# A change to a kernel

A Trainium2 kernel in raw Bass. Each change is traced through the code before it is run; then its result is given, and at the end why.

## The inputs

From the reference program:

~~~python
D_MODEL = 1024
BATCH = 1
SEQ = 2048
DEPTH = 1
N_MIXERS = 2
N_DIFF_LAYERS = (DEPTH + N_MIXERS - 1) // N_MIXERS
N_RET_LAYERS = DEPTH // N_MIXERS
DIFF_HEADS = 8
DIFF_HEAD_DIM = D_MODEL // DIFF_HEADS // 2
DIFF_V_DIM = 2 * DIFF_HEAD_DIM
Q_BLOCK = 128
NUM_BUCKETS = 32
MAX_EXACT = NUM_BUCKETS // 2
MAX_DISTANCE = 128
RET_HEADS = 4
RET_QK_DIM = D_MODEL
RET_HEAD_DK = RET_QK_DIM // RET_HEADS
RET_V_DIM = 2 * D_MODEL
RET_HEAD_DV = RET_V_DIM // RET_HEADS
RET_CHUNK = 128
RET_IN_DIM = 2 * RET_QK_DIM + 2 * RET_V_DIM
N_GROUPS = 4
EXPERTS_PER_GROUP = 8
N_EXPERTS = N_GROUPS * EXPERTS_PER_GROUP
TOP_K_INNER = 2
EXPERT_FF = D_MODEL // 2
ROW_BLOCK = 128
RMS_EPS = 1e-6
SUBLN_EPS = 1e-5
kernel_name = "hybrid_diffattn_retnet_hmoe"
_drawn_inputs = setup_inputs
def setup_inputs(seed: int = 0) -> dict:
    key = jax.random.key(seed)
    ks = jax.random.split(key, 20)
    def nrm(k, shape, scale):
        return jax.random.normal(k, shape, jnp.float32) * scale
    return {
        "x": nrm(ks[0], (BATCH, SEQ, D_MODEL), 1.0),
        "rel_bias_table": nrm(ks[1], (NUM_BUCKETS, DIFF_HEADS), 0.2),
        "norm_mix": 1.0 + nrm(ks[2], (DEPTH, D_MODEL), 0.01),
        "norm_ffn": 1.0 + nrm(ks[3], (DEPTH, D_MODEL), 0.01),
        "norm_final": 1.0 + nrm(ks[4], (D_MODEL,), 0.01),
        "diff_w_in": nrm(ks[5], (N_DIFF_LAYERS, D_MODEL, 3 * D_MODEL), D_MODEL ** -0.5),
        "diff_lambda_qk": nrm(ks[6], (N_DIFF_LAYERS, 4, DIFF_HEAD_DIM), 0.1),
        "diff_subln": 1.0 + nrm(ks[7], (N_DIFF_LAYERS, DIFF_V_DIM), 0.01),
        "diff_w_out": nrm(ks[8], (N_DIFF_LAYERS, D_MODEL, D_MODEL), D_MODEL ** -0.5),
        "ret_w_in": nrm(ks[9], (N_RET_LAYERS, D_MODEL, RET_IN_DIM), D_MODEL ** -0.5),
        "ret_w_out": nrm(ks[10], (N_RET_LAYERS, RET_V_DIM, D_MODEL), RET_V_DIM ** -0.5),
        "moe_w_group": nrm(ks[11], (DEPTH, D_MODEL, N_GROUPS), D_MODEL ** -0.5),
        "moe_b_group": nrm(ks[12], (DEPTH, N_GROUPS), 0.01),
        "moe_w_expert": nrm(ks[13], (DEPTH, D_MODEL, N_EXPERTS), D_MODEL ** -0.5),
        "moe_b_expert": nrm(ks[14], (DEPTH, N_EXPERTS), 0.01),
        "moe_w_gate": nrm(ks[15], (DEPTH, N_EXPERTS, D_MODEL, EXPERT_FF), D_MODEL ** -0.5),
        "moe_w_up": nrm(ks[16], (DEPTH, N_EXPERTS, D_MODEL, EXPERT_FF), D_MODEL ** -0.5),
        "moe_w_down": nrm(ks[17], (DEPTH, N_EXPERTS, EXPERT_FF, D_MODEL), EXPERT_FF ** -0.5),
    }
def setup_inputs(seed=0):
    import zlib
    import numpy as np
    out = dict(_drawn_inputs(seed))
    spreads = {}
    factors = {'norm_mix': 3.012,
     'norm_ffn': 3.744,
     'norm_final': 5.755,
     'diff_subln': 3.761,
     'moe_b_group': 7.57,
     'moe_b_expert': 4.816}
    for name, (base, spread) in spreads.items():
        noise = np.random.default_rng([zlib.crc32(name.encode()), seed]).standard_normal(out[name].shape)
        drawn = base * np.exp(spread * noise) if base else spread * noise
        out[name] = jnp.asarray(drawn.astype(out[name].dtype))
    for name, factor in factors.items():
        out[name] = (out[name] * factor).astype(out[name].dtype)
    return out
~~~

## The kernel

This version passes the check below. Parts that the changes do not touch are left out, as marked.

~~~python
from contextlib import ExitStack
import concourse.bass as bass
from concourse import mybir
F32 = mybir.dt.float32
F32R = mybir.dt.float32r
I32 = mybir.dt.int32
U32 = mybir.dt.uint32
ALU = mybir.AluOpType
ACT = mybir.ActivationFunctionType
AX = mybir.AxisListType
P = 128
SEQ = 2048
D = 1024
TILES = SEQ // P
KC = D // P
# ... lines 16 to 21 left out
def gate(eng, sem, value, passed):
    eng.wait_ge(sem, value)
    eng.sem_inc(passed, 1)
def project(nc, io, keep, scratch, sem):
    GROUPS = SEQ // 512
    WB = 256
    QKB = 2 * D // WB
    VB = D // WB
    BLOCKS = QKB + VB
    x_rows = io["x"].rearrange("o (t p) d -> (o t) p d", p=P)
    w_rows = io["diff_w_in"].rearrange("o (c p) n -> p (o c) n", p=P)
    with ExitStack() as ctx:
        def sb(name, shape, dt=F32):
# ... lines 35 to 44 stand in the diff
        unskewed = xt[:, 2:4, :].rearrange("p a d -> p (a d)")
        onehot, z = sb("onehot", [32, 2 * P]), sb("z", [HEADS, 3 * P])
        table, z0, flip = sb("table", [32, HEADS]), sb("z0", [HEADS, 1]), sb("flip", [P, P])
        sumsq = sb("sumsq", [P, 2, 4])
        root = sb("root", [P, 2, 4])
        rstd = sb("rstd", [P, 2, 4])
        eps = sb("eps", [P, 1])
        ps = ctx.enter_context(nc.psum_tensor("ps1", [P, 8, 512], F32))
        ident = keep["ident"]
        s = lambda name: sem("a_" + name)
# ... lines 55 to 61 left out
        k0_in = sem("b_k_in0")
        passed = sem("passed")
        ident_set = keep["ident_set"]
        block = ctx.enter_context(nc.Block())
# ... lines 66 to 70 left out
        def x_tile(g, i):
            return (xt if g % 2 == 0 else stage.bitcast(F32))[:, i, :]
# ... lines 73 to 75 left out
        def _(sp):
            sp.dma_start(table[:, :], io["rel_bias_table"]).then_inc(tab_in, 16)
            sp.dma_start(onehot[:, :], io["bucket_of_distance"][:, 0:2 * P]).then_inc(tab_in, 16)
            sp.dma_start(g_row[:, :], io["norm_mix"].to_broadcast([P, D])).then_inc(g_in, 16)
            for g in range(GROUPS):
                if g == 2:
                    sp.wait_ge(z_set, 3)
                    sp.dma_start(scratch["z"], z[:, :]).then_inc(moved, 16)
# ... lines 84 to 89 left out
            zt = scratch["z"]
            sp.dma_start(skewed.rearrange("p (h c) -> p h c", h=HEADS),
                         bass.AP(tensor=zt.tensor, offset=0, ap=[[1, P], [3 * P, HEADS], [1, 2 * P]])).then_inc(tab_in, 16)
            sp.wait_ge(z_set, 7)
            sp.dma_start(scratch["near"].rearrange("h p c -> p h c"),
                         unskewed.rearrange("p (h c) -> p h c", h=HEADS)).then_inc(moved, 16)
            with sp.Fori(0, QKB) as b:
                for n in range(8):
                    sp.wait_ge(out_lo, b * 8 + (BANKS + n + 1))
                    dst = scratch["qk"][bass.ds(b * 2 + n // 4, 1)].rearrange("o h p t -> p (o h) t")
                    sp.dma_start(dst[:, :, (n % 4) * 512:(n % 4) * 512 + 512],
                                 stage[:, n % 4, :].bitcast(F32).rearrange("p (h t) -> p h t", h=2)).then_inc(stored[n % 4], 16)
# ... lines 102 to 104 left out
            for hl in range(2):
                sp.dma_start(k0[hl * HALF:(hl + 1) * HALF].bitcast(F32),
                             scratch["qk"][HEADS, hl].rearrange("(m d) t -> d m t", m=2)).then_inc(k0_in, 16)
            with sp.Fori(0, VB) as b:
                for n in range(TILES):
                    sp.wait_ge(out_lo, b * TILES + (BANKS + QK_FILLS + n + 1))
                    dst = scratch["v"][bass.ds(b * 2, 2), n].rearrange("h p e -> p h e")
                    sp.dma_start(dst, stage[:, n % 4, 0:WB].bitcast(F32).rearrange("p (h e) -> p h e", h=2)
# ... lines 113 to 116 left out
        def _(pool):
# ... lines 118 to 126 left out
            with pool.Fori(0, BLOCKS) as b:
                gate(pool, w_split, b + 1, passed)
                pool.dma_start(w_raw[:, :, :], w_rows[:, :, bass.ds(b * WB, WB)]).then_inc(w_in, 16)
        @block.scalar
        def _(act):
# ... lines 132 to 147 left out
            for t in range(TILES):
                act.wait_ge(turned, t + 1 + TURNED0)
                nc.scalar.activation(hnT_hi[:, :, t * P:(t + 1) * P], turned_tile(t), ACT.Copy).then_inc(hn_hi, 1)
                if t + MEASURED < TILES:
                    measure(t + MEASURED)
            def take(fill, n, slot_uses, dst, src):
                act.wait_ge(filled, fill + 1)
                act.wait_ge(stored[n % 4], slot_uses + 1)
                nc.scalar.activation(dst, src, ACT.Copy).then_inc(out_hi, 1)
            with act.Fori(0, QKB) as b:
                for n in range(8):
                    take(b * 8 + n + 1, n, b * 32 + 16 * (n // 4), stage[:, n % 4, 0:512], ps[:, n, :])
            act.wait_ge(out_lo, BANKS + QK_FILLS)
            with act.Fori(0, VB) as b:
                for n in range(TILES):
                    act.wait_ge(filled, b * TILES + (QK_FILLS + n + 2))
                    act.wait_ge(stored[n % 4], b * 64 + (QKB * 32 + 16 * (n // 4) + 1))
                    nc.scalar.activation(stage[:, n % 4, 0:WB].bitcast(F32), ps[:, n % 8, 0:WB], ACT.Copy).then_inc(out_lo, 1)
        @block.vector
        def _(dve):
# ... lines 168 to 189 left out
            def split(b, slot, freed=None):
                dve.wait_ge(w_in, b * 16 + 16)
                if freed is not None:
                    dve.wait_ge(filled, freed + 1)
                nc.vector.tensor_copy(w_hi[:, slot], w_raw[:, :, :]).then_inc(w_hi_set, 1)
                dve.wait_ge(w_hi_set, b + 1)
                nc.vector.tensor_tensor(w_lo[:, slot], w_raw[:, :, :], w_hi[:, slot].bitcast(F32),
# ... lines 197 to 212 left out
            with dve.Fori(0, QKB // 2) as b2:
                for half in range(2):
                    split(b2 * 2 + half + 1, 1 - half, b2 * 16 + half * 8)
                    for n in range(8):
                        take(b2 * 16 + half * 8 + n + 1, stage[:, n % 4, 512:1024], stage[:, n % 4, 0:512], ps[:, n, :])
# ... lines 218 to 221 left out
        def _(pe):
# ... lines 223 to 227 left out
            for t in range(TILES):
# ... lines 229 to 233 left out
                for c in range(KC):
# ... lines 235 to 246 left out
            with pe.Fori(0, QKB // 2) as b2:
                for half in range(2):
                    pe.wait_ge(w_split, b2 * 2 + (half + 2))
                    for n in range(8):
                        if half == 0 and n == 2:
                            pe.wait_ge(z_set, 7)
                        pe.wait_ge(out_lo, b2 * 16 + (half * 8 + n + 1))
# ... lines 254 to 260 left out
            with pe.Fori(0, VB // 2) as b2:
                for half in range(2):
                    pe.wait_ge(w_split, b2 * 2 + (QKB + half + 2))
                    for n in range(TILES):
                        pe.wait_ge(out_lo, b2 * (2 * TILES) + (QK_FILLS + half * TILES + n + 1))
# ... lines 266 to 272 left out
def attend(nc, io, keep, scratch, sem):
# ... lines 274 to 297 left out
    BEGIN, END = -LEAD // 4, NU + 8
    slots, c, scored_cost, turned_cost = {}, 0, 0.0, 4 * BEGIN
# ... lines 300 to 304 left out
        slots[n] = range(start, c)
        turned_cost += tiles(n) if 0 <= n < NU else 4
    slot_of = {c: n for n, cs in slots.items() for c in cs}
    def ring(capacity):
        at, live, offsets, frees, freed = 0, [], [], [], -1
        for r, (g, i) in enumerate(rows):
# ... lines 311 to 313 left out
            while any(o < at + w and at < o + n for _, o, n in live):
                freed = live.pop(0)[0]
# ... lines 316 to 342 left out
    with ExitStack() as ctx:
        def sb(name, shape, dt=F32):
            return ctx.enter_context(nc.sbuf_tensor(name, shape, dt))
# ... lines 346 to 350 left out
        p1_ring = keep["p1_ring"]
# ... lines 352 to 368 left out
        s = lambda name: sem("b_" + name)
# ... lines 370 to 377 left out
        passed = sem("passed")
# ... lines 379 to 381 left out
        def p1(r, k0, k1):
            return p1_ring[:, p1_at[r] + k0:p1_at[r] + k1]
        def load_k(eng, h):
            for hl in range(2):
                eng.dma_start(k_st[h % 2][hl * HALF:(hl + 1) * HALF].bitcast(F32),
                              scratch["qk"][HEADS + h, hl].rearrange("(m d) t -> d m t", m=2)).then_inc(k_in[h % 2], 16)
        def load_near(eng, h):
            eng.dma_start(near[:, h % 2, :], scratch["near"][h]).then_inc(k_in[h % 2], 16)
        def load_v(eng, h):
            eng.dma_start(v_st[:, h % 2], scratch["v"][h].rearrange("t p e -> p t e")).then_inc(v_in[h % 2], 16)
# ... lines 392 to 399 left out
        def _(sp):
# ... lines 401 to 409 left out
            for n in range(BEGIN, END):
# ... lines 411 to 432 left out
                if n == NU:
                    gate(sp, mixed, NR, passed)
                    sp.dma_start(keep["wo_raw"], io["diff_w_out"].rearrange("o (c p) n -> p (o c) n", p=P)
                                 [:, 0:KC // 2]).then_inc(wo_in, 16)
            sp.wait_ge(nil_out, 16 * (BLOCKS_MAX - EXPERTS))
# ... lines 438 to 440 left out
        def _(pool):
            pool.memset(nil[:, :], 0.0).then_inc(nil_set, 1)
            for r, (g, i) in enumerate(rows):
                w = (i + 1) * P
                pool.wait_ge(coefed, r + 1)
                pool.tensor_scalar(p1(r, 0, w), p1(r, 0, w), coef[:, r % 8, :], 0.0, ALU.mult, ALU.add).then_inc(scaled, 1)
                pool.wait_ge(scaled, r + 1)
                pool.tensor_tensor(p0(r, 0, w), p0(r, 0, w), p1(r, 0, w), ALU.add).then_inc(mixed, 1)
        @block.scalar
        def _(act):
# ... lines 451 to 455 left out
            for n in range(BEGIN, END):
                if 0 <= n < NU:
# ... lines 458 to 461 left out
                    nc.scalar.activation(aT[:, n % A_RING, a0 * P:], ps_t[:, turn_of["T", n] % 2, a0 * P:],
                                         ACT.Copy).then_inc(t_out, 1)
                for g in range(NG):
                    if last_unit[g] + V_LAG == n:
# ... lines 466 to 468 left out
                        nc.scalar.activation(oT[:, :], ps_o[:, g % 2, :], ACT.Copy).then_inc(oT_set, 1)
# ... lines 470 to 547 left out
        def _(pe):
# ... lines 549 to 602 left out
            for n in range(BEGIN, END):
                for c in slots[n]:
# ... lines 605 to 612 left out
EXPERTS = 32
GROUPS_E = 4
PER_GROUP = EXPERTS // GROUPS_E
FF = 512
FC = FF // P
ROUTES = GROUPS_E + EXPERTS
SLOTS = EXPERTS * SEQ + P
BLOCKS_MAX = 2 * SEQ // P + EXPERTS
COLS = 7
GS, DS = 4, 2
GC, DC = KC // GS, FC // DS
def expert_rows(w, e, j, n):
    r = w.rearrange("o e (c p) n -> p (o e) c n", p=P)
    return r[:, bass.ds(e, 1), j * n:(j + 1) * n, :].rearrange("p o c n -> p (o c) n")
def load_gate_up(sp, io, raw, gu_in, e, j):
    sp.dma_start(raw[:, j, :, 0, :], expert_rows(io["moe_w_gate"], e, j, GC)).then_inc(gu_in[j], 16)
    sp.dma_start(raw[:, j, :, 1, :], expert_rows(io["moe_w_up"], e, j, GC)).then_inc(gu_in[j], 16)
def mix_and_route(nc, io, keep, scratch, sem):
    with ExitStack() as ctx:
        def sb(name, shape, dt=F32):
            return ctx.enter_context(nc.sbuf_tensor(name, shape, dt))
        wo_raw = (keep["wo_raw"], sb("wo_raw_rest", [P, KC // 2, D]))
        wo_hi = sb("wo_hi", [P, KC, D], F32R)
        wo_lo = sb("wo_lo", [P, KC, D], F32R)
# ... lines 637 to 645 left out
        w_r = sb("w_r", [P, KC, ROUTES])
# ... lines 647 to 653 left out
        le = sb("le", [P, EXPERTS])
# ... lines 655 to 657 left out
        em = sb("em", [P, EXPERTS])
# ... lines 659 to 662 left out
        own = sb("own", [P, 2, 2, EXPERTS])
        both = sb("both", [P, 2, EXPERTS])
        before = sb("before", [P, EXPERTS])
        rank = sb("rank", [P, 2, 2])
        junk = sb("junk", [P, 2, EXPERTS])
        slot_f, slot = sb("slot_f", [P, 2]), sb("slot", [P, 2, 2], I32)
        tok_f, tok = sb("tok_f", [P, 1]), sb("tok", [P, 2], I32)
        iota_e, iota_ef = sb("iota_e", [P, EXPERTS], I32), sb("iota_ef", [P, EXPERTS])
# ... lines 671 to 673 left out
        cnt_i, nb_i = sb("cnt_i", [P, EXPERTS], I32), sb("nb_i", [P, EXPERTS], I32)
        nb, upto = sb("nb", [P, EXPERTS]), sb("upto", [P, EXPERTS])
        one_e = sb("one_e", [P, EXPERTS])
        cmp = sb("cmp", [P, EXPERTS])
        tabf, tabi = sb("tabf", [P, COLS]), sb("tabi", [P, COLS], I32)
        ps_a = ctx.enter_context(nc.psum_tensor("ps_a", [P, D], F32))
        ps_b = ctx.enter_context(nc.psum_tensor("ps_b", [P, D], F32))
        ps_c = ctx.enter_context(nc.psum_tensor("ps_c", [P, D], F32))
        ps_d = ctx.enter_context(nc.psum_tensor("ps_d", [P, 512], F32))
        ps_e = ctx.enter_context(nc.psum_tensor("ps_e", [P, 512], F32))
        ident, start, kept, e_all, rank_all = (keep[k] for k in ("ident", "start", "kept", "e_all", "rank_all"))
        s = lambda name: sem("c_" + name)
        wo_in = (sem("b_wo_in"), s("wo_in"))
# ... lines 687 to 697 left out
        freed, counted, tabled, tab_set = s("freed"), s("counted"), s("tabled"), s("tab_set")
        gu_in = [sem(f"d_gu_in{j}") for j in range(GS)]
        passed = sem("passed")
        block = ctx.enter_context(nc.Block())
        x_rows = io["x"].rearrange("o (t p) d -> (o t) p d", p=P)
# ... lines 703 to 705 left out
        def steps(eng, step, after_first=None, before_loop=None):
            for n in range(DEEP):
                step(n, n % 2, n)
                if n == 0 and after_first:
                    after_first()
            if before_loop:
                before_loop()
            pairs = (TILES - 1 - DEEP) // 2
            with eng.Fori(0, pairs) as it:
                for j in range(2):
                    step(it * 2 + (DEEP + j), (DEEP + j) % 2, DEEP)
            for n in range(DEEP + 2 * pairs, TILES + DEEP):
                step(n, n % 2, n)
# ... lines 719 to 722 left out
        def tile_of(dram, t):
            return dram.rearrange("(t p) d -> t p d", p=P)[bass.ds(t, 1)].rearrange("o p d -> (o p) d")
        @block.sync
        def _(sp):
            sp.dma_start(o_t[:, 0, :], tile_of(scratch["o"], 0)).then_inc(o_in[0], 16)
            sp.dma_start(sub_g[:, :], io["diff_subln"].rearrange("o p -> p o")).then_inc(gain_in, 16)
            sp.dma_start(wo_raw[1][:, :, :], io["diff_w_out"].rearrange("o (c p) n -> p (o c) n", p=P)[:, KC // 2:]
                         ).then_inc(wo_in[1], 16)
            sp.dma_start(g2_row[:, :], io["norm_ffn"].to_broadcast([P, D])).then_inc(const_in, 16)
            sp.dma_start(w_r[:, :, 0:GROUPS_E], io["moe_w_group"].rearrange("o (c p) n -> p (o c) n", p=P)).then_inc(const_in, 16)
            sp.dma_start(w_r[:, :, GROUPS_E:], io["moe_w_expert"].rearrange("o (c p) n -> p (o c) n", p=P)).then_inc(const_in, 16)
            sp.dma_start(b_r[:, 0:GROUPS_E], io["moe_b_group"].to_broadcast([P, GROUPS_E])).then_inc(const_in, 16)
            sp.dma_start(b_r[:, GROUPS_E:], io["moe_b_expert"].to_broadcast([P, EXPERTS])).then_inc(const_in, 16)
            def step(n, par, at):
                if has(at, -1):
                    gate(sp, turned, n + TURNED0, passed)
                    sp.dma_start(o_t[:, 1 - par, :], tile_of(scratch["o"], n + 1)).then_inc(o_in[1 - par], 16)
                if has(at, 2):
                    t = n - 2
                    gate(sp, h2_set, t + 1, passed)
                    sp.dma_start(tile_of(scratch["x2"], t), x2[:, par, :]).then_inc(x2_out[par], 16)
                    sp.dma_start(tile_of(scratch["h2"], t), h2[:, par, :]).then_inc(h2_out[par], 16)
# ... lines 745 to 751 stand in the diff
            sp.wait_ge(tab_set, 1)
            sp.dma_start(scratch["tab"], tabi[:, :]).then_inc(tab_set, 16)
            sp.wait_ge(tab_set, 17)
        @block.gpsimd
        def _(pool):
# ... lines 757 to 763 left out
            pool.iota(iota_e[:, :], pattern=[[1, EXPERTS]], base=0, channel_multiplier=0).then_inc(made, 1)
# ... lines 765 to 768 left out
            pool.dma_start(scratch["slots"].rearrange("(p n) o -> p (n o)", p=P), zeros[:, :]).then_inc(zeroed, 16)
            pool.wait_ge(zeroed, 16)
            def step(n, par, at):
                if has(at, 5):
                    t, q = n - 5, 1 - par
                    gate(pool, slot_set, t + (1 + SLOT0), passed)
                    for k in range(2):
                        pool.indirect_dma_start(scratch["slots"], bass.IndirectOffsetOnAxis(ap=slot[:, q, k:k + 1], axis=0),
                                                tok[:, q:q + 1], None).then_inc(scattered, 16)
                    gate(pool, scattered, t * 32 + 32, passed)
                    pool.sem_inc(freed, 1)
            steps(pool, step)
        @block.scalar
        def _(act):
# ... lines 783 to 785 left out
            def step(n, par, at):
# ... lines 787 to 793 left out
                if has(at, 0):
# ... lines 795 to 801 left out
                    nc.scalar.activation(oT_hi[:, par, :], ps_a[:, :], ACT.Copy, scale=sub_gs[:, 0:1]).then_inc(oT_hi_set, 1)
                if has(at, 2):
# ... lines 804 to 806 left out
                    nc.scalar.activation(h2T[:, :], ps_c[:, :], ACT.Copy).then_inc(h2T_set, 1)
            def split_high():
                for half in range(2):
                    act.wait_ge(wo_in[half], 16)
                    for c in range(KC // 2):
                        nc.scalar.activation(wo_hi[:, half * (KC // 2) + c, :], wo_raw[half][:, c, :],
                                             ACT.Copy).then_inc(wo_hi_set, 1)
            steps(act, step, after_first=split_high)
        @block.vector
        def _(dve):
# ... lines 817 to 821 left out
            dve.sem_inc(freed, FREED0)
# ... lines 823 to 833 left out
            def chain(done, first):
                k = [0]
                def link(ins, alone=False):
                    k[0] += 1
                    ins.then_inc(done, 1)
                    if alone:
                        gate(dve, done, first + k[0], passed)
                    else:
                        dve.wait_ge(done, first + k[0])
                return link
            def step(n, par, at):
# ... lines 845 to 874 left out
            def choose(t, q):
# ... lines 876 to 892 left out
                link(nc.vector.tensor_scalar(own[:, q, 0, :], iota_ef[:, :], eid[:, q, 0:1], None, ALU.is_equal))
                link(nc.vector.tensor_scalar(own[:, q, 1, :], iota_ef[:, :], eid[:, q, 1:2], None, ALU.is_equal))
                nc.vector.tensor_copy(kept[:, bass.ds(t, 1), 0:4].rearrange("p o n -> p (o n)"), lg[:, 0:4])
                nc.vector.tensor_copy(kept[:, bass.ds(t, 1), 4:6].rearrange("p o n -> p (o n)"), ev[:, 0:2])
                link(nc.vector.tensor_copy(e_all[:, bass.ds(t, 1), :].rearrange("p o n -> p (o n)"), eid[:, q, :]))
                nc.vector.tensor_tensor(both[:, q, :], own[:, q, 0, :], own[:, q, 1, :], ALU.add).then_inc(both_set, 1)
            def place(t, q):
                link = chain(placed, t * 6)
                dve.wait_ge(ranked, t + 1)
                for j in range(2):
                    gate(dve, ranked, t + 1, passed)
                    link(nc.vector.tensor_tensor_reduce(junk[:, j, :], own[:, q, j, :], ps_e[:, 0:EXPERTS], 1.0, 0.0,
                                                        ALU.mult, ALU.add, rank[:, q, j:j + 1]))
                nc.vector.tensor_copy(rank_all[:, bass.ds(t, 1), :].rearrange("p o n -> p (o n)"), rank[:, q, :])
# ... lines 907 to 909 left out
                dve.wait_ge(freed, t + (FREED0 - 1))
# ... lines 911 to 913 left out
            def split_low():
                for c in range(KC):
                    dve.wait_ge(wo_hi_set, c + 1)
                    nc.vector.tensor_tensor(wo_lo[:, c, :], wo_raw[2 * c // KC][:, c % (KC // 2), :], wo_hi[:, c, :].bitcast(F32),
                                            ALU.subtract).then_inc(wo_split, 1)
                dve.wait_ge(const_in, 16 * 5)
            steps(dve, step, after_first=split_low)
            link = chain(tabled, 0)
            dve.wait_ge(counted, 1)
            link(nc.vector.tensor_scalar(cnt_i[:, :], ps_e[:, 0:EXPERTS], float(P - 1), None, ALU.add))
# ... lines 924 to 927 left out
            nc.vector.tensor_copy(tabf[:, 4:5], upto[:, EXPERTS - 1:EXPERTS])
            link(nc.vector.tensor_scalar(cmp[:, :], start[:, :], iota_pf[:, 0:1], None, ALU.is_le))
            link(nc.vector.tensor_reduce(tabf[:, 0:1], cmp[:, :], AX.X, ALU.add))
            link(nc.vector.tensor_tensor(cmp[:, :], cmp[:, :], start[:, :], ALU.mult))
            link(nc.vector.tensor_reduce(tabf[:, 5:6], cmp[:, :], AX.X, ALU.max))
            link(nc.vector.tensor_scalar(cmp[:, :], start[:, :], iota_pf[:, 0:1], None, ALU.is_equal))
            link(nc.vector.tensor_reduce(tabf[:, 3:4], cmp[:, :], AX.X, ALU.max))
            link(nc.vector.tensor_scalar(cmp[:, :], start[:, :], iota_pf[:, 0:1], 1.0, ALU.subtract, ALU.is_equal))
            link(nc.vector.tensor_reduce(tabf[:, 2:3], cmp[:, :], AX.X, ALU.max))
            link(nc.vector.tensor_scalar(tabf[:, 0:1], tabf[:, 0:1], -1.0, None, ALU.add))
            link(nc.vector.tensor_tensor(tabf[:, 6:7], iota_pf[:, 0:1], tabf[:, 5:6], ALU.subtract))
# ... lines 939 to 945 stand in the diff
            pe.sem_inc(projected, PROJECTED0)
            pe.sem_inc(routed, ROUTED0)
            pe.sem_inc(h2T_set, H2T0)
            pe.wait_ge(made, 10)
            def step(n, par, at):
                if has(at, 1):
# ... lines 952 to 955 left out
                    for o, w in ((oT_lo, wo_hi), (oT_hi, wo_lo), (oT_hi, wo_hi)):
                        for c in range(KC):
# ... lines 958 to 962 left out
                if has(at, 0):
                    pe.wait_ge(normed, n + 1)
                    pe.wait_ge(oT_lo_set, n + OT_LO0)
                    for c in range(KC):
                        mm = pe.transpose(ps_a[:, c * P:(c + 1) * P], o_t[:, par, c * P:(c + 1) * P], ident[:, :])
                    mm.then_inc(turned, 1)
                if has(at, 2):
# ... lines 970 to 972 left out
                    for c in range(KC):
                        mm = pe.transpose(ps_c[:, c * P:(c + 1) * P], h2[:, par, c * P:(c + 1) * P], ident[:, :])
                    mm.then_inc(turned2, 1)
                if has(at, 3):
# ... lines 977 to 979 left out
                    for c in range(KC):
                        mm = pe.matmul(ps_d[:, 0:ROUTES], h2T[:, c * P:(c + 1) * P], w_r[:, c, :], start=c == 0,
                                       stop=c == KC - 1)
                    mm.then_inc(routed, 1)
                if has(at, 4):
# ... lines 985 to 987 left out
                    pe.matmul(ps_e[:, 0:EXPERTS], ones[:, :], before[:, :], start=True, stop=False)
                    pe.matmul(ps_e[:, 0:EXPERTS], tri[:, :], both[:, q, :], start=False, stop=True).then_inc(ranked, 1)
            def weights_in():
                pe.wait_ge(wo_split, KC)
                pe.wait_ge(const_in, 16 * 5)
            steps(pe, step, after_first=weights_in)
            pe.wait_ge(slot_set, TILES + SLOT0)
            pe.matmul(ps_e[:, 0:EXPERTS], ones[:, :], before[:, :], start=True, stop=True).then_inc(counted, 1)
def run_experts(nc, io, keep, scratch, sem):
# ... lines 997 to 1002 stand in the diff
        d_raw = sb("d_raw", [P, DS, DC, D])
        d_hi = sb("d_hi", [P, FC, D], F32R)
        d_lo = sb("d_lo", [P, FC, D], F32R)
        table = sb("block_table", [1, P * COLS], I32)
        listed = sb("listed", [P, 1], I32)
        xg = sb("xg", [P, D])
        xT_hi, xT_lo = sb("xT_hi", [P, D], F32R), sb("xT_lo", [P, D], F32R)
        act_g = sb("act_g", [P, FF])
# ... lines 1011 to 1017 stand in the diff
        ps_x = ctx.enter_context(nc.psum_tensor("ps_x", [P, D], F32))
        ps_g = ctx.enter_context(nc.psum_tensor("ps_g", [P, 2, FF], F32))
        ps_h = ctx.enter_context(nc.psum_tensor("ps_h", [P, FF], F32))
        ps_y = ctx.enter_context(nc.psum_tensor("ps_y", [P, D], F32))
        ident, start, e_all, rank_all, dest = (keep[k] for k in ("ident", "start", "e_all", "rank_all", "dest"))
        s = lambda name: sem("d_" + name)
        gu_in, d_in = [s(f"gu_in{j}") for j in range(GS)], [s(f"d_in{j}") for j in range(DS)]
        gu_hi_set, gu_split, gu_ready, gu_used = s("gu_hi"), s("gu_split"), s("gu_ready"), s("gu_used")
        d_hi_set, d_split, d_ready, d_used = s("d_hi"), s("d_split"), s("d_ready"), s("d_used")
        table_in, listed_in, x_in, x_turned = s("table_in"), s("listed_in"), s("x_in"), s("x_turned")
        x_hi_set, x_lo_set, act_set, hid_set = s("x_hi"), s("x_lo"), s("act"), s("hid")
        h_turned, h_hi_set, h_lo_set, y_taken, y_out = s("h_turned"), s("h_hi"), s("h_lo"), s("y_taken"), s("y_out")
        iota_set, found = s("iota"), s("found")
        passed = sem("passed")
# ... lines 1032 to 1038 stand in the diff
            eng.wait_ge(table_in, 16)
            return look(eng, 0, COL_BLOCKS, EXPERTS, BLOCKS_MAX - 1)
        @block.sync
        def _(sp):
            sp.dma_start(table[:, :], scratch["tab"].rearrange("(o p) c -> o (p c)", o=1)).then_inc(table_in, 16)
            def load_down(e):
# ... lines 1045 to 1056 stand in the diff
            n = blocks_of(pool)
            with pool.Fori(0, n + 1) as b:
                at = look(pool, b, COL_LIST, 0, SLOTS - P)
                gate(pool, x_turned, b + X_TURNED0, passed)
                pool.dma_start(listed[:, :], scratch["slots"][bass.ds(at, P), :]).then_inc(listed_in, 16)
                gate(pool, listed_in, b * 16 + 16, passed)
                pool.indirect_dma_start(xg[:, :], None, scratch["h2"],
                                        bass.IndirectOffsetOnAxis(ap=listed[:, 0:1], axis=0)).then_inc(x_in, 16)
# ... lines 1065 to 1076 stand in the diff
                        act.wait_ge(d_used, freed + (j + 1))
                    act.wait_ge(d_in[j], e * 16 + 16)
                    nc.scalar.activation(d_hi[:, j * DC:(j + 1) * DC, :], d_raw[:, j], ACT.Copy).then_inc(d_hi_set, 1)
            def x_high(b):
                act.wait_ge(x_turned, b + (1 + X_TURNED0))
                nc.scalar.activation(xT_hi[:, :], ps_x[:, :], ACT.Copy).then_inc(x_hi_set, 1)
            def take_y(k):
                act.wait_ge(d_used, k * DS + D_USED0)
                act.wait_ge(y_out, k * 16 + (Y_OUT0 - 16))
                nc.scalar.activation(y_sb[:, :], ps_y[:, :], ACT.Copy).then_inc(y_taken, 1)
            def store_y(k):
                gate(act, y_taken, k + Y_TAKEN0, passed)
                act.dma_start(scratch["y"].rearrange("(b p) d -> b p d", p=P)[bass.ds(k - 1, 1)].rearrange("o p d -> (o p) d"),
                              y_sb[:, :]).then_inc(y_out, 16)
# ... lines 1091 to 1104 stand in the diff
                        d_high(e, b * DS + (D_USED0 - DS))
                act.wait_ge(h_turned, b + 1)
# ... lines 1107 to 1113 stand in the diff
            with act.Fori(1, n) as b:
                iteration(b, False)
            take_y(n)
            store_y(n)
            act.wait_ge(y_out, n * 16 + Y_OUT0)
            act.sem_inc(passed, 1)
        @block.vector
        def _(dve):
            dve.sem_inc(gu_split, GU_SPLIT0)
            dve.sem_inc(d_split, D_SPLIT0)
# ... lines 1124 to 1133 stand in the diff
            def d_low(e):
                for j in range(DS):
                    dve.wait_ge(d_hi_set, e * DS + (j + 1))
                    nc.vector.tensor_tensor(d_lo[:, j * DC:(j + 1) * DC, :], d_raw[:, j],
                                            d_hi[:, j * DC:(j + 1) * DC, :].bitcast(F32), ALU.subtract).then_inc(d_split, 1)
                    dve.wait_ge(d_split, e * DS + (j + 1 + D_SPLIT0))
                    dve.sem_inc(d_ready, 1)
            def x_low(b):
                dve.wait_ge(x_hi_set, b + 1)
                nc.vector.tensor_tensor(xT_lo[:, :], ps_x[:, :], xT_hi[:, :].bitcast(F32), ALU.subtract).then_inc(x_lo_set, 1)
# ... lines 1144 to 1159 stand in the diff
                    with dve.If(new > 0):
                        d_low(e)
                    with dve.Else():
# ... lines 1163 to 1169 stand in the diff
            with dve.Fori(1, n) as b:
                iteration(b, False)
            k = [0]
            def link(ins):
                k[0] += 1
                ins.then_inc(found, 1)
                dve.wait_ge(found, k[0])
# ... lines 1177 to 1179 left out
            link(nc.vector.tensor_tensor(own[:, :, :], iota_f[:, :].unsqueeze(1).to_broadcast([P, pairs, EXPERTS]),
                                         e_all[:, :, :].rearrange("p t k -> p (t k)").unsqueeze(2)
                                         .to_broadcast([P, pairs, EXPERTS]), ALU.is_equal))
            link(nc.vector.tensor_tensor(own[:, :, :], own[:, :, :],
                                         start[:, :].unsqueeze(1).to_broadcast([P, pairs, EXPERTS]), ALU.mult))
            link(nc.vector.tensor_reduce(first_row[:, :], own[:, :, :], AX.X, ALU.add))
# ... lines 1186 to 1190 left out
        def _(pe):
# ... lines 1192 to 1196 left out
            def turn_x(b):
                pe.wait_ge(x_in, b * 16 + 16)
                for c in range(KC):
                    mm = pe.transpose(ps_x[:, c * P:(c + 1) * P], xg[:, c * P:(c + 1) * P], ident[:, :])
                mm.then_inc(x_turned, 1)
            def gate_up(b):
                pe.wait_ge(x_lo_set, b + 1)
                for c in range(KC):
                    if c % GC == 0:
                        pe.wait_ge(gu_ready, b * GS + (c // GC + 1))
                    cs = slice(c * P, (c + 1) * P)
                    for k, (x, w) in enumerate(((xT_lo, gu_hi), (xT_hi, gu_lo), (xT_hi, gu_hi))):
                        for half in range(2):
                            mm = pe.matmul(ps_g[:, half, :], x[:, cs], w[:, c, half, :], start=c == 0 and k == 0,
                                           stop=c == KC - 1 and k == 2)
                    if c % GC == GC - 1:
# ... lines 1213 to 1218 left out
            def down(k):
                pe.wait_ge(h_lo_set, k + H_LO0)
                pe.wait_ge(y_taken, k + (Y_TAKEN0 - 1))
                for f in range(FC):
# ... lines 1223 to 1225 left out
                    for term, (h, w) in enumerate(((hT_lo, d_hi), (hT_hi, d_lo), (hT_hi, d_hi))):
                        for half in range(2):
                            hs = slice(half * 512, (half + 1) * 512)
# ... lines 1229 to 1236 left out
            with pe.Fori(1, n) as b:
# ... lines 1238 to 1242 left out
def finish(nc, io, keep, scratch, sem, out):
    RING = 4
    with ExitStack() as ctx:
        def sb(name, shape, dt=F32):
            return ctx.enter_context(nc.sbuf_tensor(name, shape, dt))
# ... lines 1248 to 1259 left out
        kept, dest = keep["kept"], keep["dest"]
        s = lambda name: sem("e_" + name)
# ... lines 1262 to 1265 left out
        passed = sem("passed")
        block = ctx.enter_context(nc.Block())
# ... lines 1268 to 1270 left out
        def _(sp):
            sp.dma_start(g_row[:, :], io["norm_final"].rearrange("(o d) -> o d", o=1).to_broadcast([P, D])).then_inc(g_in, 16)
            def load(t, i):
                gate(sp, stored[i], t * 4 - 4 * i + STORED0 if i else t * 4 + STORED0, passed)
                sp.dma_start(acc[:, i, :], scratch["x2"].rearrange("(t p) d -> t p d", p=P)[bass.ds(t, 1)]
# ... lines 1276 to 1278 left out
            def store(t, i):
                gate(sp, done, t + 1, passed)
                sp.dma_start(out_rows[bass.ds(t, 1)].rearrange("o p d -> (o p) d"), acc[:, i, :]).then_inc(stored[i], 16)
            with sp.Fori(0, TILES // RING - 1) as q:
# ... lines 1283 to 1292 left out
        def _(pool):
            pool.memset(eps[:, :], 1e-6).then_inc(eps_set, 1)
            with pool.Fori(0, TILES // RING) as q:
                for i in range(RING):
                    gate(pool, added, q * RING + (i + 1), passed)
                    pool.tensor_copy(rows[:, i, :], dest[:, bass.ds(q * (2 * RING) + 2 * i, 2)]).then_inc(rows_set, 1)
                    gate(pool, rows_set, q * RING + (i + 1), passed)
                    for k in range(2):
                        pool.indirect_dma_start(y[:, i, k, :], None, scratch["y"],
                                                bass.IndirectOffsetOnAxis(ap=rows[:, i, k:k + 1], axis=0)).then_inc(y_in[i], 16)
        @block.scalar
        def _(act):
# ... lines 1305 to 1309 left out
            with act.Fori(0, TILES // RING) as q:
# ... lines 1311 to 1318 left out
        def _(dve):
# ... lines 1320 to 1323 left out
            def link(ins):
                k[0] += 1
                ins.then_inc(weigh, 1)
                dve.wait_ge(weigh, k[0])
# ... lines 1328 to 1344 left out
            with dve.Fori(0, TILES // RING) as q:
                for i in range(RING):
# ... lines 1347 to 1349 left out
                    nc.vector.scalar_tensor_tensor(out=a, in0=y[:, i, 0, :], scalar=w_all[:, 0, bass.ds(q * RING + i, 1)],
                                                   in1=a, op0=ALU.mult, op1=ALU.add).then_inc(mixed, 1)
                    dve.wait_ge(mixed, q * RING + (i + 1))
                    nc.vector.scalar_tensor_tensor(out=a, in0=y[:, i, 1, :], scalar=w_all[:, 1, bass.ds(q * RING + i, 1)],
# ... lines 1354 to 1357 left out
def build(nc, io, out):
    with ExitStack() as ctx:
        sems = {}
        def sem(name):
            if name not in sems:
                sems[name] = ctx.enter_context(nc.semaphore(name))
            return sems[name]
        def sb(name, shape, dt=F32):
            return ctx.enter_context(nc.sbuf_tensor(name, shape, dt))
        keep = {"ident": sb("ident", [P, P]), "ident_set": sem("ident_set")}
        scratch = {
            "qk": nc.dram_tensor("qk", (2 * HEADS, 2, P, SEQ), F32).ap(),
            "v": nc.dram_tensor("v", (HEADS, TILES, P, P), F32).ap(),
            "z": nc.dram_tensor("z_rows", (HEADS, 3 * P), F32).ap(),
            "near": nc.dram_tensor("near_rows", (HEADS, P, 2 * P), F32).ap(),
            "o": nc.dram_tensor("o_rows", (SEQ, D), F32).ap(),
            "x2": nc.dram_tensor("x2_rows", (SEQ, D), F32).ap(),
            "h2": nc.dram_tensor("h2_rows", (SEQ, D), F32).ap(),
            "slots": nc.dram_tensor("slots", (SLOTS, 1), I32).ap(),
# ... lines 1377 to 1396 stand in the diff
        "diff_w_out", "moe_w_group", "moe_b_group", "moe_w_expert", "moe_b_expert", "moe_w_gate", "moe_w_up",
        "moe_w_down"]
def distance_buckets(buckets=32, most=128):
    import math
    import numpy as np
# ... lines 1402 to 1407 left out
def kernel(**inputs):
# ... lines 1409 to 1412 left out
    arrays, io = {}, {}
    for name in _INS:
        a = np.ascontiguousarray(inputs[name])
        arrays["in_" + name] = a
        io[name] = nc.dram_tensor("in_" + name, a.shape, mybir.dt.from_np(a.dtype), kind="ExternalInput").ap()
    a = distance_buckets()
    arrays["in_bucket_of_distance"] = a
    io["bucket_of_distance"] = nc.dram_tensor("in_bucket_of_distance", a.shape, F32, kind="ExternalInput").ap()
    out = nc.dram_tensor("out", (1, SEQ, D), F32, kind="ExternalOutput").ap()
    build(nc, io, out)
    return run(nc, [arrays], core_ids=[0]).results[0]["out"]
~~~

## The check

Each version is built for the chip and then run in the instruction-level simulator with its race detector on. The run must end, and the outputs must be finite and agree with the reference within bounds. A version can fail by a data race, a semaphore race, a deadlock, NaN or inf, wrong values, a read of memory that it has not written, or a refusal by the build. The simulator fills memory that was never written with NaN and refuses most reads of bytes that still belong to an earlier tile.

## Change 1, to the kernel above

~~~diff
--- before.py
+++ after.py
@@ -35,10 +35,9 @@
             return ctx.enter_context(nc.sbuf_tensor(name, shape, dt))
         hnT_hi = sb("hnT_hi", [P, KC, SEQ], F32R)
         hnT_lo = sb("hnT_lo", [P, KC, SEQ], F32R)
-        w_raw = sb("w_raw", [P, KC, WB])
+        w_raw, stage = keep["w_raw"], keep["stage"]
         w_hi = sb("w_hi", [P, 2, KC, WB], F32R)
         w_lo = sb("w_lo", [P, 2, KC, WB], F32R)
-        stage = sb("stage", [P, 4, 2 * 512], F32R)
         g_row = sb("g_row", [P, D])
         xt, k0 = keep["xt"], keep["k0"]
         skewed = xt[:, 0:2, :].rearrange("p a d -> p (a d)")
@@ -745,7 +744,7 @@
                 if has(at, 0):
                     gate(sp, x2_out[par], uses(n, par) + OUT0, passed)
                     sp.dma_start(x2[:, par, :], x_rows[bass.ds(n, 1)].rearrange("o p d -> (o p) d")).then_inc(x_in[par], 16)
-            steps(sp, step, before_loop=lambda: [load_gate_up(sp, io, keep["gu_raw"], gu_in, 0, j) for j in range(GS)])
+            steps(sp, step, before_loop=lambda: [load_gate_up(sp, io, keep["gu_raw"][:, 0], gu_in, 0, j) for j in range(GS)])
             for k in range(2):
                 sp.wait_ge(x2_out[k], 8 * TILES + OUT0)
                 sp.wait_ge(h2_out[k], 8 * TILES + OUT0)
@@ -939,7 +938,8 @@
             link(nc.vector.tensor_scalar(tabf[:, 6:7], tabf[:, 6:7], float(P), None, ALU.mult))
             link(nc.vector.scalar_tensor_tensor(out=tabf[:, 1:2], in0=tabf[:, 0:1], scalar=float(SEQ), in1=tabf[:, 6:7],
                                                 op0=ALU.mult, op1=ALU.add))
-            nc.vector.tensor_copy(tabi[:, :], tabf[:, :]).then_inc(tab_set, 1)
+            link(nc.vector.tensor_copy(tabi[:, :], tabf[:, :]))
+            nc.vector.tensor_scalar(tabi[:, 5:6], tabi[:, 0:1], 1, 1, ALU.bitwise_and, ALU.bitwise_xor).then_inc(tab_set, 1)
         @block.tensor
         def _(pe):
             pe.sem_inc(turned, TURNED0)
@@ -997,6 +997,7 @@
     with ExitStack() as ctx:
         def sb(name, shape, dt=F32):
             return ctx.enter_context(nc.sbuf_tensor(name, shape, dt))
+        ctx.enter_context(nc.sbuf_tensor("gu_place", [P, 2, GS, GC, 2, FF], F32))
         gu_raw = keep["gu_raw"]
         gu_hi = sb("gu_hi", [P, KC, 2, FF], F32R)
         gu_lo = sb("gu_lo", [P, KC, 2, FF], F32R)
@@ -1011,7 +1012,7 @@
         hid = sb("hid", [P, FF])
         hT_hi, hT_lo = sb("hT_hi", [P, FF], F32R), sb("hT_lo", [P, FF], F32R)
         y_sb = sb("y_sb", [P, D])
-        own = sb("own_all", [P, 2 * TILES, EXPERTS])
+        own = gu_raw[:, 0, 0, 0].rearrange("p a (t e) -> p (a t) e", e=EXPERTS)
         first_row = sb("first_row", [P, 2 * TILES])
         iota_i, iota_f = sb("iota_i4", [P, EXPERTS], I32), sb("iota_f4", [P, EXPERTS])
         dest_f = sb("dest_f", [P, 2 * TILES])
@@ -1032,7 +1033,9 @@
         block = ctx.enter_context(nc.Block())
         GU_SPLIT0, D_SPLIT0, D_READY0, D_USED0, X_TURNED0, Y_TAKEN0, Y_OUT0, H_LO0 = GS, DS, DS, DS, 1, 2, 17, 1
         EARLY, LATE = range(GS // 4), range(GS // 4, GS)
-        COL_EXPERT, COL_LIST, COL_NEXT, COL_FIRST, COL_BLOCKS = range(5)
+        COL_EXPERT, COL_LIST, COL_NEXT, COL_FIRST, COL_BLOCKS, COL_HALF = range(6)
+        def raw(half, j):
+            return gu_raw[:, bass.ds(half, 1), j].rearrange("p o c a n -> p (o c) a n")
         def look(eng, b, column, least, most):
             return eng.value_load(table[0:1, bass.ds(b * COLS + column, 1)], min_val=least, max_val=most)
         def blocks_of(eng):
@@ -1045,12 +1048,18 @@
                 for j in range(DS):
                     gate(sp, d_split, e * DS + (j + 1), passed)
                     sp.dma_start(d_raw[:, j, :, :], expert_rows(io["moe_w_down"], e, j, DC)).then_inc(d_in[j], 16)
-            with sp.Fori(0, EXPERTS - 1) as e:
+            def load_next(e):
+                for j in range(GS):
+                    gate(sp, gu_in[j], e * 32, passed)
+                    if e >= 2:
+                        gate(sp, gu_split, (e - 2) * GS + (GU_SPLIT0 + j + 1), passed)
+                    load_gate_up(sp, io, gu_raw[:, e % 2], gu_in, e, j)
+            load_down(0)
+            load_next(1)
+            for e in range(1, EXPERTS):
+                if e + 1 < EXPERTS:
+                    load_next(e + 1)
                 load_down(e)
-                for j in range(GS):
-                    gate(sp, gu_split, e * GS + (GS + j + 1), passed)
-                    load_gate_up(sp, io, gu_raw, gu_in, e + 1, j)
-            load_down(EXPERTS - 1)
         @block.gpsimd
         def _(pool):
             pool.iota(iota_i[:, :], pattern=[[1, EXPERTS]], base=0, channel_multiplier=0).then_inc(iota_set, 1)
@@ -1065,12 +1074,12 @@
         @block.scalar
         def _(act):
             n = blocks_of(act)
-            def gu_high(e, freed, slots):
+            def gu_high(e, half, freed, slots):
                 for j in slots:
                     if freed is not None:
                         act.wait_ge(gu_used, freed + (j + 1))
                     act.wait_ge(gu_in[j], e * 32 + 32)
-                    nc.scalar.activation(gu_hi[:, j * GC:(j + 1) * GC], gu_raw[:, j], ACT.Copy).then_inc(gu_hi_set, 1)
+                    nc.scalar.activation(gu_hi[:, j * GC:(j + 1) * GC], raw(half, j), ACT.Copy).then_inc(gu_hi_set, 1)
             def d_high(e, freed):
                 for j in range(DS):
                     if freed is not None:
@@ -1091,14 +1100,15 @@
             def iteration(b, first):
                 e = look(act, b, COL_EXPERT, 0, EXPERTS - 1)
                 more = look(act, b, COL_NEXT, 0, 1)
+                half = look(act, b, COL_HALF, 0, 1)
                 new = look(act, b, COL_FIRST, 0, 1)
                 with act.If(more > 0):
-                    gu_high(e + 1, b * GS, EARLY)
+                    gu_high(e + 1, half, b * GS, EARLY)
                 act.wait_ge(gu_used, b * GS + GS)
                 nc.scalar.activation(act_g[:, :], ps_g[:, 0, :], ACT.Silu).then_inc(act_set, 1)
                 x_high(b + 1)
                 with act.If(more > 0):
-                    gu_high(e + 1, b * GS, LATE)
+                    gu_high(e + 1, half, b * GS, LATE)
                 if not first:
                     take_y(b)
                     with act.If(new > 0):
@@ -1107,7 +1117,7 @@
                 nc.scalar.activation(hT_hi[:, :], ps_h[:, :], ACT.Copy).then_inc(h_hi_set, 1)
                 if not first:
                     store_y(b)
-            gu_high(0, None, range(GS))
+            gu_high(0, 0, None, range(GS))
             d_high(0, None)
             x_high(0)
             iteration(0, True)
@@ -1124,10 +1134,10 @@
             dve.sem_inc(d_ready, D_READY0)
             dve.sem_inc(h_lo_set, H_LO0)
             n = blocks_of(dve)
-            def gu_low(e, slots):
+            def gu_low(e, half, slots):
                 for j in slots:
                     dve.wait_ge(gu_hi_set, e * GS + (j + 1))
-                    nc.vector.tensor_tensor(gu_lo[:, j * GC:(j + 1) * GC], gu_raw[:, j],
+                    nc.vector.tensor_tensor(gu_lo[:, j * GC:(j + 1) * GC], raw(half, j),
                                             gu_hi[:, j * GC:(j + 1) * GC].bitcast(F32), ALU.subtract).then_inc(gu_split, 1)
                     dve.wait_ge(gu_split, e * GS + (j + 1 + GU_SPLIT0))
                     dve.sem_inc(gu_ready, 1)
@@ -1144,16 +1154,17 @@
             def iteration(b, first):
                 e = look(dve, b, COL_EXPERT, 0, EXPERTS - 1)
                 more = look(dve, b, COL_NEXT, 0, 1)
+                half = look(dve, b, COL_HALF, 0, 1)
                 new = look(dve, b, COL_FIRST, 0, 1)
                 with dve.If(more > 0):
-                    gu_low(e + 1, EARLY)
+                    gu_low(e + 1, half, EARLY)
                 with dve.Else():
                     dve.sem_inc(gu_ready, len(EARLY))
                 dve.wait_ge(act_set, b + 1)
                 nc.vector.tensor_tensor(hid[:, :], act_g[:, :], ps_g[:, 1, :], ALU.mult).then_inc(hid_set, 1)
                 x_low(b + 1)
                 with dve.If(more > 0):
-                    gu_low(e + 1, LATE)
+                    gu_low(e + 1, half, LATE)
                 with dve.Else():
                     dve.sem_inc(gu_ready, len(LATE))
                 if not first:
@@ -1163,7 +1174,7 @@
                         dve.sem_inc(d_ready, DS)
                 dve.wait_ge(h_hi_set, b + 1)
                 nc.vector.tensor_tensor(hT_lo[:, :], ps_h[:, :], hT_hi[:, :].bitcast(F32), ALU.subtract).then_inc(h_lo_set, 1)
-            gu_low(0, range(GS))
+            gu_low(0, 0, range(GS))
             d_low(0)
             x_low(0)
             iteration(0, True)
@@ -1377,20 +1388,27 @@
             "y": nc.dram_tensor("y_rows", (BLOCKS_MAX * P, D), F32).ap(),
             "tab": nc.dram_tensor("tab", (P, COLS), I32).ap(),
         }
+        p1 = ctx.enter_context(ExitStack())
+        with nc.sbuf_tensor("w_raw", [P, KC, D // 4], F32, side="right") as w_raw:
+            with nc.sbuf_tensor("stage", [P, 4, D], F32R, side="right") as stage:
+                keep["w_raw"], keep["stage"] = w_raw, stage
+        keep["p1_ring"] = p1.enter_context(nc.sbuf_tensor("p1_ring", [P, 24 * 256], F32, side="right"))
         with nc.sbuf_tensor("xt", [P, 4, D], F32, side="right") as xt:
             keep["xt"] = xt
         k0 = ctx.enter_context(ExitStack())
         keep["k0"] = k0.enter_context(nc.sbuf_tensor("k0", [P, 2, SEQ], F32R, side="right"))
         project(nc, io, keep, scratch, sem)
-        keep["p1_ring"] = sb("p1_ring", [P, 24 * 256])
         keep["wo_raw"] = keep["p1_ring"][:, 0:KC // 2 * D].rearrange("p (c n) -> p c n", c=KC // 2)
         attend(nc, io, keep, scratch, sem)
         k0.close()
         keep["start"], keep["kept"] = sb("start", [P, 32]), sb("kept", [P, TILES, 6])
         keep["e_all"], keep["rank_all"] = sb("e_all", [P, TILES, 2]), sb("rank_all", [P, TILES, 2])
         keep["dest"] = sb("dest", [P, 2 * TILES], I32)
-        keep["gu_raw"] = sb("gu_raw", [P, GS, GC, 2, FF])
-        mix_and_route(nc, io, keep, scratch, sem)
+        with nc.sbuf_tensor("gu_raw", [P, 2, GS, GC, 2, FF], F32) as gu_raw:
+            keep["gu_raw"] = gu_raw
+        with nc.sbuf_tensor("gu_first", [P, GS, GC, 2, FF], F32):
+            mix_and_route(nc, io, keep, scratch, sem)
+        p1.close()
         run_experts(nc, io, keep, scratch, sem)
         finish(nc, io, keep, scratch, sem, out)
 _INS = ["x", "rel_bias_table", "norm_mix", "norm_ffn", "norm_final", "diff_w_in", "diff_lambda_qk", "diff_subln",
~~~

### Trace

1. The hunks in order.
 - `project`: `w_raw` (8 KiB per partition) and `stage` (16 KiB) come from `keep`.
 - `mix_and_route`, SP: the first gate/up load goes to `keep["gu_raw"][:, 0]`.
 - `mix_and_route`, Vector: `tabi[:, 5:6]` is computed from `tabi[:, 0:1]`; `tab_set` moves to that instruction.
 - `run_experts`: a 64 KiB `gu_place`; `own` becomes a view of `gu_raw`; `COL_HALF` and `raw(half, j)` are new.
 - SP: the `Fori` becomes an unrolled loop with `load_next`, using `gu_in`, `gu_split`, `d_split`.
 - Scalar and Vector: `half` is read from the table and chooses the half of `gu_raw`.
 - `build`: `p1_ring` goes to the right side over `w_raw` and `stage`; `gu_raw` is opened and closed, then `gu_first`; `p1.close()` is added.

2. Do the right-side addresses line up? `w_raw` is 8·256·4 = 8192 bytes and `stage` is 4·1024·4 = 16384, opened inside it: 24576 together. `p1_ring` is 24·256·4 = 24576, entered after both closed, so it covers exactly those bytes. `xt` and then `k0` (16384 each) stack below. Closing order is `k0.close()` then `p1.close()`, last in first out. Before the edit, `project` held `w_raw` and `stage` on the left, so its total does not move.

3. Can `attend` write `p1_ring` while `project` still uses `stage` or `w_raw`? `w_raw` loads end at b = 11 and are consumed by the splits. The `stage` stores feed `scratch["v"]`, which `load_v` in `attend` reads, so their completion has to be ordered there; the deciding lines after the v-store are left out. The two phases are separate `Block`s. Nothing printed shows an unordered pair.

4. `wo_raw` is the first 4096 elements of `p1_ring`, loaded in `attend` behind `gate(sp, mixed, NR, passed)` and read by `split_high` and `split_low`. `p1.close()` stands after `mix_and_route`, so the bytes stay reserved through both readers.

5. Does `gu_raw` keep its address? It is opened at the left top after `dest`, 2·4·2·2·512·4 = 65536 bytes, then closed. `gu_first` (32768) opens at the same offset and equals half 0. The half-1 bytes belong to mix buffers such as `wo_raw_rest` and part of `wo_hi`; during the mix only `[:, 0]` is loaded. On leaving, `gu_place` is the first allocation of `run_experts`, so it starts at that offset with all 65536. `gu_raw` is written and read under its own name, so closed.

6. First write to half 1: `load_next(1)` on SP. SP has passed `sp.wait_ge(tab_set, 17)`. `tab_set` reaches 1 only after Vector saw `counted`, which PE raises after its last step, so the readers of `wo_hi` are finished.

7. Space in `run_experts`, in bytes. `gu_place` 65536, `gu_hi` and `gu_lo` 65536, `d_raw`, `d_hi`, `d_lo` 49152: 180224. Table 3584, `xg` 4096, `xT` pair 8192, `act_g` 2048, `hid` 2048, `hT` pair 4096, `y_sb` 4096: 208384. `first_row`, two iotas, `dest_f` 512, `listed` at most 32: 208928. Kept tensors: 512+128+384+128+128+128 = 1408: 210336. The Trainium skill's SBUF page gives about 208 KiB usable, 212992. It fits by about 2,500. Without the 24576 of `p1_ring` and the 4096 of `own_all` leaving, it would not.

8. Is the table column right? `link(tensor_copy)` waits for completion, then column 5 = (e & 1) ^ 1. With e = 0 the result is 1, e = 1 gives 0, e = 30 gives 1: the parity of e + 1. The operands are int32 and both ops bitwise; the skill's Vector page on raw-bit mode says scalars stay raw there. Column 5 of `tabf` was scratch, already used by the `tabf[:, 6:7]` subtract. SP waits for `tab_set` 1, which comes after both writes; 17 after the store is unchanged. `look(..., COL_HALF, 0, 1)` stays in range, and 5 < COLS = 7.

9. Do loads overwrite a half still being read? `gu_split` starts at 4, and expert e slot j completes at 4e + 5 + j. `load_next(e)` waits for `(e - 2) * GS + (GU_SPLIT0 + j + 1)`: e = 2 needs 5 + j, expert 0; e = 17 needs 65 + j, expert 15 (60 + 5 + j); e = 31 needs 121 + j, expert 29. Vector's `gu_low` waited on `gu_hi_set`, so Scalar's read of the same slot is also finished. The half is e % 2, the same as e − 2.

10. Could two experts' increments on `gu_in[j]` mix? Each load adds 32. `gate(sp, gu_in[j], e * 32, passed)` holds expert e until e − 1 has fully landed. Scalar waits for `e * 32 + 32`, so no partial count from a later load can meet it. The DMA page warns of exactly that sharing; this gate answers it. For e = 1 the value is 32, from the mix loads on the same `d_gu_in{j}`.

11. Deadlock? SP order: `load_down(0)` (`d_split` ≥ 1, 2; preset 2), `load_next(1)`, then `load_next(2)`, `load_down(1)`, `load_next(3)`, `load_down(2)`, and so on. `load_next(2)` needs the split of expert 0, done before iteration 0. `load_down(1)` needs `d_split` 3 and 4 from `d_low(0)`, also before. `load_next(3)` needs all slots of expert 1, split in the last block of expert 0, whose data `load_next(1)` supplied. `load_down(2)` then needs `d_low(1)`, in the first block of expert 1, fed by `load_down(1)`. In general `load_down(e)` sits behind the gu split of e − 1, which precedes expert e's blocks. At e = 31 only `load_down(31)` remains. No cycle.

12. `raw(half, j)`: `[P, 1, 2, 2, 512]` becomes `[P, 2, 2, 512]`, matching `gu_hi[:, j * GC:(j + 1) * GC]`. The merge of a size-1 axis is the form `expert_rows` uses. Scalar and Vector both read SBUF legally.

13. `own`: `gu_raw[:, 0, 0, 0]` is `[P, 2, 512]`; (a t) has steps 512 and 32 with t = 16, so it merges to `[P, 32, 32]`. It overwrites half 0, slot 0, last loaded for expert 30. Vector itself waited for `gu_split` of expert 30 slot 0 before the final loop end, and Scalar's read and the DMA came earlier on that chain. Expert 31 uses half 1. No load follows, provided every expert has a block, which the old gated loop over all experts needed as well for SP to finish.

14. Weighing. The riskiest new access is the DMA into a reused half, closed by the `gu_split` gate at `(e - 2) * GS + ...` together with the `gu_in` gate. Remaining doubt lies in the margin of about 2,500 bytes and in the unprinted end of `project`. The forecast is that the version passes.

Verdict before the run: it passes the check (chance of passing: 86 in 100).

### Result

The version passed the check. It also gave the right result on a Trainium2 chip.

## Why change 1 passed

A near version read memory that it had not written, or went out of bounds:

~~~text
RuntimeError: Attempt to read data for sbuf tensor gu_raw2 (id: 111) accessed memory that's potentially conflicting with
  - gu_raw (line 1406, 
~~~

From that version to this one:

~~~diff
--- before.py
+++ after.py
@@ -745,5 +745,5 @@
                     gate(sp, x2_out[par], uses(n, par) + OUT0, passed)
                     sp.dma_start(x2[:, par, :], x_rows[bass.ds(n, 1)].rearrange("o p d -> (o p) d")).then_inc(x_in[par], 16)
-            steps(sp, step, before_loop=lambda: [load_gate_up(sp, io, keep["gu_raw"], gu_in, 0, j) for j in range(GS)])
+            steps(sp, step, before_loop=lambda: [load_gate_up(sp, io, keep["gu_raw"][:, 0], gu_in, 0, j) for j in range(GS)])
             for k in range(2):
                 sp.wait_ge(x2_out[k], 8 * TILES + OUT0)
@@ -998,5 +998,6 @@
         def sb(name, shape, dt=F32):
             return ctx.enter_context(nc.sbuf_tensor(name, shape, dt))
-        gu_raw = sb("gu_raw2", [P, 2, GS, GC, 2, FF])
+        ctx.enter_context(nc.sbuf_tensor("gu_place", [P, 2, GS, GC, 2, FF], F32))
+        gu_raw = keep["gu_raw"]
         gu_hi = sb("gu_hi", [P, KC, 2, FF], F32R)
         gu_lo = sb("gu_lo", [P, KC, 2, FF], F32R)
@@ -1404,6 +1405,7 @@
         keep["e_all"], keep["rank_all"] = sb("e_all", [P, TILES, 2]), sb("rank_all", [P, TILES, 2])
         keep["dest"] = sb("dest", [P, 2 * TILES], I32)
-        with nc.sbuf_tensor("gu_raw", [P, GS, GC, 2, FF], F32) as gu_raw:
+        with nc.sbuf_tensor("gu_raw", [P, 2, GS, GC, 2, FF], F32) as gu_raw:
             keep["gu_raw"] = gu_raw
+        with nc.sbuf_tensor("gu_first", [P, GS, GC, 2, FF], F32):
             mix_and_route(nc, io, keep, scratch, sem)
         p1.close()
~~~

The change could most easily have broken where gate/up data loaded during `mix_and_route` is read in `run_experts`, after that phase's SBUF has been laid out anew. The first expert's load is now `load_gate_up(sp, io, keep["gu_raw"][:, 0], gu_in, 0, j)`, and `run_experts` reads it through the same handle, `gu_raw = keep["gu_raw"]`. The bytes are held twice by tensors never accessed by name: `gu_first` covers half 0 during the mix, and `gu_place`, entered first in `run_experts`, covers both halves afterwards. Both start where `gu_raw` was opened and closed.

The near version loaded into a one-half `gu_raw` and read through a second tensor, `gu_raw = sb("gu_raw2", [P, 2, GS, GC, 2, FF])`. Its run stopped with "Attempt to read data for sbuf tensor gu_raw2 ... potentially conflicting with - gu_raw". The addresses likely coincided, but the bytes still belonged to the tensor that had written them; the read was likely the first split of expert 0. The rule comes from the check above and the message: most reads of bytes that still belong to an earlier tile are refused. The lines that differ take `gu_raw` from `keep` with a two-half shape, load its half 0, and add `gu_first` and `gu_place` to hold the bytes; they make writer and reader one tensor.

The trace in hindsight. The forecast was right. Step 5 decided it: that `gu_raw` is "written and read under its own name" is exactly what the near version lacked.

Recounted and holding: 24576 bytes for `p1_ring`; 65536 against 32768; 210336 against about 208 KiB, a margin of about 2,500; the `gu_split` thresholds 5, 65 and 121 plus j; the `gu_in` gate at 32 per expert; the parity in column 5.

No step's conclusion is false. Step 2's word "stack" is wrong for `xt` and `k0`: `xt` is closed before `k0` is opened, so the two take the same 16384 bytes next to `p1_ring`.

Step 3 rested on left-out lines at the end of `project`, and step 13 on every expert having a block. The pass settles both for this input in the simulator, along with the space margin in the build; the chip run gave the right result.

To carry over. When a buffer filled in one phase is read in the next after its allocation is closed and reopened, check that writer and reader use the same tensor handle and that a placeholder holds those bytes in each phase; at equal addresses, most reads of its data under a new name are refused.
